# A change to a kernel

A Trainium2 kernel in raw Bass. Each change is traced through the code before it is run; then its result is given, and at the end why.

## The inputs

From the reference program:

~~~python
D_MODEL = 1024
BATCH = 1
SEQ = 512
DEPTH = 4
N_MIXERS = 3
HEAD_DIM = 64
N_HEADS = D_MODEL // HEAD_DIM
Q_BLOCK = 128
NSA_KV_GROUPS = 4
NSA_CMP_LEN = 32
NSA_CMP_STRIDE = 16
NSA_CMP_HIDDEN = 256
NSA_SEL_LEN = 64
NSA_TOP_N = 16
NSA_WINDOW = 512
NSA_IN_DIM = N_HEADS * HEAD_DIM + 6 * NSA_KV_GROUPS * HEAD_DIM + 3 * N_HEADS
SB_IN_DIM = 3 * N_HEADS * HEAD_DIM
SWA_KV_HEADS = 2
SWA_WINDOW = 128
SWA_IN_DIM = (N_HEADS + 2 * SWA_KV_HEADS) * HEAD_DIM
D_FF = 2816
CONV_WIDTH = 3
RMS_EPS = 1e-6
NEG_INF = -1e30
SEL_FORCE = 1e4
N_NSA_LAYERS = (DEPTH + 2) // 3
N_SB_LAYERS = (DEPTH + 1) // 3
N_SWA_LAYERS = DEPTH // 3
kernel_name = "hybrid_nsa_stickbreak_swasink_convffn"
_drawn_inputs = setup_inputs
def setup_inputs(seed: int = 0) -> dict:
    key = jax.random.key(seed)
    ks = jax.random.split(key, 20)
    f32 = jnp.float32
    hd = N_HEADS * HEAD_DIM
    def nrm(k, shape, fan_in):
        return jax.random.normal(k, shape, f32) * fan_in ** -0.5
    return {
        'x': jax.random.normal(ks[0], (BATCH, SEQ, D_MODEL), f32),
        'norm_g': 1.0 + 0.1 * jax.random.normal(ks[1], (DEPTH, 4, D_MODEL), f32),
        'nsa_w_in': nrm(ks[2], (N_NSA_LAYERS, D_MODEL, NSA_IN_DIM), D_MODEL),
        'nsa_cmp_pos': 0.1 * jax.random.normal(ks[3], (N_NSA_LAYERS, 2, NSA_CMP_LEN, HEAD_DIM), f32),
        'nsa_cmp_w1': nrm(ks[4], (N_NSA_LAYERS, 2, NSA_CMP_LEN * HEAD_DIM, NSA_CMP_HIDDEN), NSA_CMP_LEN * HEAD_DIM),
        'nsa_cmp_w2': nrm(ks[5], (N_NSA_LAYERS, 2, NSA_CMP_HIDDEN, HEAD_DIM), NSA_CMP_HIDDEN),
        'nsa_w_out': nrm(ks[6], (N_NSA_LAYERS, hd, D_MODEL), hd),
        'sb_w_in': nrm(ks[7], (N_SB_LAYERS, D_MODEL, SB_IN_DIM), D_MODEL),
        'sb_w_out': nrm(ks[8], (N_SB_LAYERS, hd, D_MODEL), hd),
        'swa_w_in': nrm(ks[9], (N_SWA_LAYERS, D_MODEL, SWA_IN_DIM), D_MODEL),
        'swa_sinks': 0.5 * jax.random.normal(ks[10], (N_SWA_LAYERS, N_HEADS), f32),
        'swa_w_out': nrm(ks[11], (N_SWA_LAYERS, hd, D_MODEL), hd),
        'ffn_w_up': nrm(ks[12], (DEPTH, D_MODEL, 2 * D_FF), D_MODEL),
        'ffn_conv_w': nrm(ks[13], (DEPTH, CONV_WIDTH, 2 * D_FF), CONV_WIDTH),
        'ffn_conv_b': 0.02 * jax.random.normal(ks[14], (DEPTH, 2 * D_FF), f32),
        'ffn_w_down': nrm(ks[15], (DEPTH, D_FF, D_MODEL), D_FF),
    }
def setup_inputs(seed=0):
    import zlib
    import numpy as np
    out = dict(_drawn_inputs(seed))
    spreads = {}
    factors = {}
    for name, (base, spread) in spreads.items():
        noise = np.random.default_rng([zlib.crc32(name.encode()), seed]).standard_normal(out[name].shape)
        drawn = base * np.exp(spread * noise) if base else spread * noise
        out[name] = jnp.asarray(drawn.astype(out[name].dtype))
    for name, factor in factors.items():
        out[name] = (out[name] * factor).astype(out[name].dtype)
    return out
~~~

## The kernel

This version passes the check below. Parts that the changes do not touch are left out, as marked.

~~~python
from contextlib import ExitStack
import numpy as np
import concourse.bass as bass
from concourse import mybir
F32 = mybir.dt.float32
F32R = mybir.dt.float32r
ALU = mybir.AluOpType
ACT = mybir.ActivationFunctionType
AX_X = mybir.AxisListType.X
P = 128
D = 1024
# ... lines 12 to 17 stand in the diff
G = 4
R = H // G
SG = 2
DFF = 2816
FC = DFF // P
CMP_LEN, CMP_STRIDE, CMP_HID = 32, 16, 256
# ... lines 24 to 29 left out
RING = 4
AHEAD = 3
UP_PANELS = FC // 2
UP_UNITS = 4 * UP_PANELS
DOWN_UNITS = FC
OUT_UNITS = 2 * DC // 2
# ... lines 36 to 42 left out
class Marks:
    def __init__(self, sem, start=0):
        self.sem, self.n, self.off, self.first = sem, start, None, start
    def then(self, ins):
        ins.then_inc(self.sem, 1)
        self.n += 1
        return self.n if self.off is None else self.off + self.n
# ... lines 50 to 59 left out
        self.kinds = kinds
        self.mix_u, self.out_u, self.up_u, self.down_u = [], [], [], []
        self.mix_p, self.out_p, self.up_p, self.down_p = [], [], [], []
# ... lines 63 to 79 left out
def hybrid_layers(nc, ins, out, kinds=KIND):
    plan = Plan(kinds)
    base0 = (nc.sbuf_base + 63) // 64 * 64
    with ExitStack() as ctx:
        def sem(name):
            return ctx.enter_context(nc.semaphore(name))
        K = 1024
        A_ = 96 * K
        T_ = 184 * K
        class Space:
            def __init__(self, start, end):
                self.at, self.end = start, end
            def __call__(self, name, shape, dt):
                size = int(np.prod(shape[1:])) * (2 if dt == mybir.dt.bfloat16 else 4)
                t = nc.alloc_sbuf_tensor_at(name, shape, dt, offset=base0 + self.at)
                self.at += (size + 31) // 32 * 32
                assert self.at <= self.end, (name, self.at, self.end)
                return t
        fixed = Space(0, A_)
        h = fixed("h", [P, DC, T], F32)
        xh = fixed("xh", [P, DC, T], F32R)
        xl = fixed("xl", [P, DC, T], F32R)
        w_raw = fixed("w_raw", [P, RING, 1024], F32)
        w_hi = fixed("w_hi", [P, RING, 1024], F32R)
        w_lo = fixed("w_lo", [P, RING, 1024], F32R)
        small = Space(T_, 208 * K - 128)
        ones = small("ones", [P, P], F32)
        norm_g = small("norm_g", [P, DEPTH * 4, DC], F32)
# ... lines 108 to 113 stand in the diff
        ffn_t = Space(t_start, t_start + 16 * K + 256)
        ident = Space(t_start + 16 * K + 256, small.end)("ident", [P, P], F32)
        xo = ffn_t("xo", [P, 4, T + 2], F32)
        cv = ffn_t("cv", [P, 4, T], F32)
        norm_t = Space(t_start, small.end)
        sq = norm_t("sq", [P, 4, T], F32)
        ss = norm_t("ss", [P, T], F32)
        rn = norm_t("rn", [P, T], F32)
        dh = norm_t("dh", [P, 2, T], F32)
        arena = Space(A_, T_)
        ah = arena("ah", [P, FC, T], F32R)
        al = arena("al", [P, FC, T], F32R)
        mix_u = Space(A_, T_)("mix_u", [P, DC, T], F32)
        ffn_u = Space(16 * K, 32 * K)("ffn_u", [P, DC, T], F32)
        psum = ctx.enter_context(nc.psum_tensor("psum", [P, 8, 512], F32))
        consts_landed = sem("consts_landed")
        conv_landed = sem("conv_landed")
        x_landed = [sem(f"x_landed{k}") for k in range(DC // 2)]
        raw_landed = [sem(f"raw_landed{k}") for k in range(RING)]
        hi_done = sem("hi_done")
        split_done = sem("split_done")
        bank_done = sem("bank_done")
        units_done = sem("units_done")
        evac_v = sem("evac_v")
        evac_s = sem("evac_s")
        ones_set = sem("ones_set")
        v_chain = sem("v_chain")
        s_chain = sem("s_chain")
        g_chain = sem("g_chain")
        sq_done = sem("sq_done")
# ... lines 144 to 151 stand in the diff
        sqh_done = sem("sqh_done")
        ssh_done = sem("ssh_done")
        rsum_done = sem("rsum_done")
        rsum_read = sem("rsum_read")
        rb_done = sem("rb_done")
        zeros_set = sem("zeros_set")
# ... lines 158 to 166 left out
        for kind in kinds:
# ... lines 168 to 170 left out
        def panel_free(pe, p, i=None, step=0):
            if p >= 2:
                pe.wait_ge(evac_v, at(i, step, v_after[p - 1]))
                if s_after[p - 1]:
                    pe.wait_ge(evac_s, s_after[p - 1])
        def bank(p, o):
            return psum[:, 4 * (p % 2) + o, :]
        def load_unit(sp, src, u, i=None):
            if u >= RING or i is not None:
                sp.wait_ge(split_done, at(i, 4, u - RING + 1))
            sp.dma_start(w_raw[:, u % RING, :], src).then_inc(raw_landed[u % RING], 16)
# ... lines 182 to 192 left out
        def split_hi(act, u, i=None):
            if u >= plan.units:
                return
            act.wait_ge(raw_landed[u % RING], at(i, 16, 16 * (u // RING + 1)))
            if u >= RING or i is not None:
                act.wait_ge(units_done, at(i, 4, u - RING + 1))
            nc.scalar.activation(w_hi[:, u % RING, :], w_raw[:, u % RING, :], ACT.Copy).then_inc(hi_done, 1)
        def split_lo(dve, u, i=None):
            if u >= plan.units:
                return
            dve.wait_ge(hi_done, at(i, 4, u + 1))
            nc.vector.tensor_tensor(w_lo[:, u % RING, :], w_raw[:, u % RING, :],
                                    w_hi[:, u % RING, :].bitcast(F32), ALU.subtract).then_inc(split_done, 1)
# ... lines 206 to 223 left out
        def unit_products(pe, p, u, xhi, xlo, first, last, i=None, between=None):
            pe.wait_ge(split_done, at(i, 4, u + 1))
            unit_matmuls(p, u, xhi, xlo, first, last, last, between)
        def unit_matmuls(p, u, xhi, xlo, first, last, by_bank, between=None):
            wh = w_hi[:, u % RING, :].rearrange("p (k o c) -> p k o c", k=2, c=P)
            wl = w_lo[:, u % RING, :].rearrange("p (k o c) -> p k o c", k=2, c=P)
            order = [(k, o) for o in range(4) for k in range(2)] if by_bank else [(k, o) for k in range(2) for o in range(4)]
            for k, o in order:
                if between and k == 0:
                    between(o)
                nc.tensor.matmul(bank(p, o), wh[:, k, o, :], xhi(k), start=(first and k == 0), stop=False)
                nc.tensor.matmul(bank(p, o), wl[:, k, o, :], xhi(k), start=False, stop=False)
                mm = nc.tensor.matmul(bank(p, o), wh[:, k, o, :], xlo(k), start=False, stop=(last and k == 1))
                if by_bank and k == 1 and o < 3:
                    mm.then_inc(bank_done, 1)
            mm.then_inc(units_done, 1)
        def first_panel(pe, p, u0, n):
            panel_free(pe, p)
            for j in range(4):
                u = u0 + j
                wh = w_hi[:, u % RING, :].rearrange("p (k o c) -> p k o c", k=2, c=P)
# ... lines 245 to 258 stand in the diff
            def sums_taken(o):
                if o == (2 if by_token else 3):
                    pe.wait_ge(rsum_read, n + 1)
            for j in range(4):
                pe.wait_ge(split_done, u0 + j + 1)
                unit_matmuls(p, u0 + j, lambda k: xh[:, 2 * j + k, :], lambda k: xl[:, 2 * j + k, :], j == 0, j == 3,
                             False) if j else first_by_bank(p, u0, sums_taken)
        def first_by_bank(p, u, before):
            wh = w_hi[:, u % RING, :].rearrange("p (k o c) -> p k o c", k=2, c=P)
            wl = w_lo[:, u % RING, :].rearrange("p (k o c) -> p k o c", k=2, c=P)
            for o in range(4):
                before(o)
                for k in range(2):
                    nc.tensor.matmul(bank(p, o), wh[:, k, o, :], xh[:, k, :], start=(k == 0), stop=False)
                    nc.tensor.matmul(bank(p, o), wl[:, k, o, :], xh[:, k, :], start=False, stop=False)
                    mm = nc.tensor.matmul(bank(p, o), wh[:, k, o, :], xl[:, k, :], start=False, stop=False)
            mm.then_inc(units_done, 1)
        def x_panel(pe, p, u0, n, i=None, step=0, turn=4, ready=None, output=False, before=None, between=None):
            panel_free(pe, p, i, step)
            for j in range(4):
# ... lines 279 to 282 left out
                pe.wait_ge(split_done, at(i, turn, pe_u + 1))
                unit_matmuls(p, pe_u, lambda k: xh[:, 2 * j + k, :], lambda k: xl[:, 2 * j + k, :], j == 0, j == 3,
                             output and j == 3, between if j == 3 else None)
        def pe_rsum(pe, n, p, by_token):
            pe.wait_ge(ssh_done, 8 * (n + 1))
            panel_free(pe, p)
            mm = nc.tensor.matmul(bank(p, 3), ones[:], ss[:], start=True, stop=True)
            if by_token:
                for t in range(TC):
                    mm = nc.tensor.matmul(bank(p, 2)[:, t:t + 1], ss[:, t * P:(t + 1) * P], ones[:, 0:1],
                                          start=(t == 0), stop=(t == TC - 1), skip_group_check=True)
            mm.then_inc(rsum_done, 1)
# ... lines 295 to 303 stand in the diff
        def pe_post(pe, s, p, o):
# ... lines 305 to 330 stand in the diff
            m = ch.then(nc.gpsimd.tensor_tensor(ss[:], sq[:, 0, :], sq[:, 1, :], ALU.add))
            pool.wait_ge(sq_done, 8 * s + 3)
            pool.wait_ge(g_chain, m)
            m = ch.then(nc.gpsimd.tensor_tensor(ss[:], ss[:], sq[:, 2, :], ALU.add))
            pool.wait_ge(sq_done, 8 * s + 4)
# ... lines 336 to 345 stand in the diff
                                               xh[:, c, :].bitcast(F32), ALU.mult, ALU.subtract).then_inc(x_ready, 1)
            if u is None:
                for c in range(DC):
                    dve.wait_ge(x_landed[c // 2], 16)
                    low(c)
# ... lines 351 to 384 stand in the diff
            for c in range(2, DC):
                pool.wait_ge(sqh_done, 8 * (s + 1) + c + 1)
                pool.wait_ge(ssh_done, 8 * (s + 1) + c)
                nc.gpsimd.tensor_tensor(ss[:], ss[:], sq[:, c % 4, :], ALU.add).then_inc(ssh_done, 1)
        def pe_ffn(pe, l, n):
            u0, p0 = plan.up_u[l], plan.up_p[l]
# ... lines 391 to 397 left out
            for half in range(2):
                d0, p = plan.down_u[l] + FC // 2 * half, plan.down_p[l] + half
                s = 2 * l + 1 if kinds[0] else l
                panel_free(pe, p)
                turns = (FC // 2 - 2) // 4
                def down_unit(k, i=None):
                    pe.wait_ge(a_ready, at(i, 8, FC * l + 2 * k + 2))
# ... lines 405 to 415 left out
        def act_ffn_panel(act, l, p, i, steps):
# ... lines 417 to 419 left out
            if 0 in steps:
                if i is None or p == 0:
                    act.wait_ge(conv_landed, 32 * (l + 1))
                for q in (0, 1, 2, 3):
# ... lines 424 to 426 left out
                    nc.scalar.activation(cv[:, o, :], xo[:, o, 2:T + 2], ACT.Identity, bias=conv_b[:, bass.ds(cc, 1)],
                                         scale=conv_w[:, 2, bass.ds(cc, 1)]).then_inc(tap_done, 1)
# ... lines 429 to 432 left out
            if 2 in steps:
                for a in range(2):
                    act.wait_ge(prod_done, n2 + (a + 1))
                    nc.scalar.activation(ah[:, bass.ds(col + a, 1), :], cv[:, 2 + a, :], ACT.Copy).then_inc(ah_done, 1)
        def dve_ffn_panel(dve, ch, l, p, i, steps):
# ... lines 438 to 441 left out
            if 0 in steps:
                dve.wait_ge(units_done, at(i, 8, plan.up_u[l] + 4 * (p + 1)))
                if l or p:
                    dve.wait_ge(conv_done, n4)
                for q in range(4):
# ... lines 447 to 449 left out
                    nc.vector.tensor_tensor(xo[:, o, 2:T + 2], bank(pp, o), rb[:], ALU.mult).then_inc(xo_done, 1)
                dve.wait_ge(xo_done, n4 + 4)
                dve.sem_inc(evac_v, 1)
            for a in range(2):
                if 1 + a in steps:
# ... lines 455 to 460 left out
                    for o, m in zip((a, 2 + a), marks):
                        cc = col + (a + FC * (o // 2))
                        dve.wait_ge(v_chain, m)
                        nc.vector.scalar_tensor_tensor(
                            cv[:, o, :], xo[:, o, 0:T], conv_w[:, 0, bass.ds(cc, 1)], cv[:, o, :], ALU.mult, ALU.add).then_inc(conv_done, 1)
# ... lines 466 to 470 left out
        def pool_ffn(pool, l):
            with pool.Fori(0, UP_PANELS) as i:
                for a in range(2):
                    pool.wait_ge(silu_done, i * 2 + (2 * UP_PANELS * l + a + 1))
                    pool.wait_ge(conv_done, i * 4 + (4 * UP_PANELS * l + 2 * a + 2))
                    nc.gpsimd.tensor_tensor(cv[:, 2 + a, :], cv[:, a, :], cv[:, 2 + a, :], ALU.mult).then_inc(prod_done, 1)
        def act_ffn(act, ch, l, n, s):
# ... lines 478 to 490 left out
            d0 = plan.down_u[l]
# ... lines 492 to 496 left out
        def split_hi8(act, u, i):
            act.wait_ge(raw_landed[u % RING], i * 32 + 16 * (u // RING + 1))
            act.wait_ge(units_done, i * 8 + (u - RING + 1))
            nc.scalar.activation(w_hi[:, u % RING, :], w_raw[:, u % RING, :], ACT.Copy).then_inc(hi_done, 1)
        def split_lo8(dve, u, i):
            dve.wait_ge(hi_done, i * 8 + (u + 1))
            nc.vector.tensor_tensor(w_lo[:, u % RING, :], w_raw[:, u % RING, :],
                                    w_hi[:, u % RING, :].bitcast(F32), ALU.subtract).then_inc(split_done, 1)
        def dve_ffn(dve, ch, l, n, s):
            u0 = plan.up_u[l]
# ... lines 507 to 512 left out
            with dve.Fori(0, (UP_PANELS - 1) // 2) as i:
                ch.enter(i, 8)
                for k in range(2):
                    for j in range(4):
                        c = u0 + 4 * (k + 1) + j + AHEAD
                        split_lo8(dve, c, i)
                        dve_ffn_panel(dve, ch, l, k, i, (j,))
            ch.leave((UP_PANELS - 1) // 2)
# ... lines 521 to 530 stand in the diff
        slopes = tail(2048, "slopes", [P, H])
        sinks = tail(2112, "sinks", [P, H])
        mins = tail(2176, "mins", [P, 32])
        rsums = tail(2304, "rsums", [P, 32])
        coef = tail(2432, "coef", [P, 2, TC])
        esink = tail(2720, "esink", [P, 2, TC])
        neg_sinks = tail(2752, "neg_sinks", [P, H])
        soft = Space(t_start, t_start + 16 * K + 256)
# ... lines 539 to 542 left out
        stats = Space(tb_at, soft.end)("stats", [P, 4, TC, H], F32)
        ns = Space(A_, T_)
# ... lines 545 to 662 left out
        def sp_mixer(sp, l, kind):
# ... lines 664 to 667 left out
            if l:
                sp.wait_ge(units_done, plan.mix_u[l])
            if kind == "nsa":
                for dst, src in ((gw, "nsa_gw"), (w2k, "nsa_w2k"), (w2v, "nsa_w2v"), (pos, "nsa_pos")):
                    sp.dma_start(dst[:], ins[src][j]).then_inc(mix_landed, 16)
                for dst, src in ((dcm, "dcm"), (seen, "seen"), (dist, "dist"), (slopes, "slopes"), (sinks, "sinks")):
                    sp.dma_start(dst[:], ins[src]).then_inc(mix_landed, 16)
# ... lines 675 to 685 left out
        def kv_panel(pe, p, us, js=range(4)):
            if 0 in js:
                panel_free(pe, p)
            for j in js:
                u = us[j]
                pe.wait_ge(split_done, u + 1)
                wh = w_hi[:, u % RING, :].rearrange("p (k c) -> p k c", k=2)
                wl = w_lo[:, u % RING, :].rearrange("p (k c) -> p k c", k=2)
                for k in range(2):
# ... lines 695 to 698 left out
                    for t in range(TC):
                        tok = slice(t * P, (t + 1) * P)
                        mm = three(bank(p, 2 + t // 2)[:, 256 * (t % 2):256 * (t % 2) + 256], xh[:, c, tok], xl[:, c, tok],
                                   wh[:, k, 256:512], wl[:, k, 256:512], c == 0 and t % 2 == 0, c == DC - 1,
                                   skip_group_check=True)
                mm.then_inc(units_done, 1)
        def act_k(act, l, b, c0, n_o, rep=1):
            for o in range(n_o):
                act.wait_ge(kt_done, kc_before[l] + c0 + o + 1)
                for a in range(2):
                    g = 2 * o + a
                    src = ktmp[64 * a:64 * a + 64, o, :].unsqueeze(1).to_broadcast([64, rep, T])
                    for e in (a, 1 - a):
                        nc.scalar.activation(kh[b][64 * e:64 * e + 64, g * rep:(g + 1) * rep, :], src, ACT.Copy).then_inc(kh_done, 1)
        def dve_k_low(dve, ch, l, b, c0, n_o, rep=1):
# ... lines 714 to 764 left out
        def pe_attention(pe, l, kind):
# ... lines 766 to 784 left out
            def turn(it, more):
# ... lines 786 to 793 left out
                def values(s):
# ... lines 795 to 799 left out
                    for j in range(nk):
                        mm = nc.tensor.matmul(psum[:, 6 + job % 2, i * DH:(i + 1) * DH], pt[:, s % 2, j * P:(j + 1) * P],
                                              vt[b][:, k0 + j, bass.ds(it * DH, DH)], start=(j == 0), stop=(j == nk - 1),
                                              skip_group_check=True)
# ... lines 804 to 816 left out
        def dve_attention(dve, ch, l, kind, late=None):
# ... lines 818 to 826 left out
            def biased(it, s):
# ... lines 828 to 835 left out
                bias = tb[:, r % 2, T - nk * P:T] if kind == "nsa" else tb[:, r % 2, 2 * P - nk * P:2 * P]
                c = 4 * job + i
                dve.sem_inc(v_passed, 1)
                x = nc.vector.tensor_tensor_reduce(out=sp_[:, s % 4, 0:nk * P], in0=psum[:, s % 4, 0:nk * P], in1=bias,
                                                   scale=1.0, scalar=3e38, op0=ALU.add, op1=ALU.min,
# ... lines 841 to 850 left out
            def turn(it, more):
                def output(job, steps):
# ... lines 853 to 868 left out
                    if 3 in steps:
# ... lines 870 to 873 left out
                        if kind == "nsa":
                            dve.wait_ge(oa_done, it * (n // 4) + (OM_FREE + oa0 + job - 1))
                            nc.vector.tensor_tensor(om[:, job % 2, :, :], bk, bc, ALU.mult).then_inc(om_done, 1)
                        else:
                            nc.vector.tensor_tensor(ot[:, :, bass.ds((it * R + r) * DH, DH)], bk, bc, ALU.mult).then_inc(om_done, 1)
# ... lines 879 to 911 left out
        def act_attention(act, l, kind, late=None):
# ... lines 913 to 916 left out
            def queries(it, r):
# ... lines 918 to 921 left out
                nc.scalar.activation(qs[s_, r % 2, :], qt[s_, bass.ds(it * 2 + r // 2, 1), :], ACT.Copy).then_inc(qh_done, 1)
            def turn(it, more):
                def exps(s):
# ... lines 925 to 931 left out
                    nc.scalar.activation(sp_[:, s % 4, 0:nk * P], sp_[:, s % 4, 0:nk * P], ACT.Exp, scale=-1.0,
                                         bias=mins[:, c:c + 1], accum_out=rsums[:, c:c + 1]).then_inc(exp_done, 1)
                    if kind == "swa" and i == 0:
                        act.wait_ge(om_done, it * (n // 4) + (OM_FREE + j0 + job - 1))
                        nc.scalar.activation(esink[:, job % 2, :], mins[:, 4 * job:4 * job + 4], ACT.Exp, scale=1.0,
                                             bias=esink_bias(it, r)).then_inc(es_done, 1)
                def copy(s):
# ... lines 939 to 941 left out
                    nc.scalar.activation(pt[:, 1, 0:nk * P], psum[:, 5, 0:nk * P], ACT.Copy).then_inc(pts_done, 1)
# ... lines 943 to 957 left out
        def pool_attention(pool, l, kind):
# ... lines 959 to 962 left out
            def table(it, r):
                if r >= 2:
                    pool.wait_ge(sm_done, it * n + (s0 + 4 * nb * (r - 1)))
                pool.sem_inc(g_passed, 1)
                nc.gpsimd.tensor_tensor(tb[:, r % 2, 0:w], dist[:, 0:w],
                                        slopes[:, bass.ds(it * R + r, 1)].to_broadcast([P, w]), ALU.mult).then_inc(tb_done, 1)
            def turn(it, more):
                def add(job):
# ... lines 971 to 975 left out
                    pool.sem_inc(g_passed, 1)
                    nc.gpsimd.tensor_tensor(dst, dst, om[:, job % 2, :, :], ALU.add).then_inc(oa_done, 1)
# ... lines 978 to 995 left out
        def act_turn_o(act, l, p):
            for c in range(DC):
                act.wait_ge(ott_done, 8 * l + c + 1)
                nc.scalar.activation(xh[:, c, :], bank(p + 1, c % 4), ACT.Copy).then_inc(oh_done, 1)
        def dve_turn_o(dve, l, p):
            for c in range(DC):
                dve.wait_ge(oh_done, 8 * l + c + 1)
                nc.vector.tensor_tensor(xl[:, c, :], bank(p + 1, c % 4), xh[:, c, :].bitcast(F32), ALU.subtract).then_inc(o_ready, 1)
        def pe_out(pe, l, src):
            p, u = plan.out_p[l], plan.out_u[l]
            def turn_next(j):
                if j in (1, 2):
                    pe_turn_o(pe, l, src, p, (2 * j + 2, 2 * j + 3))
            pe_turn_o(pe, l, src, p, range(4))
# ... lines 1010 to 1012 left out
        def act_out(act, l):
            u = plan.out_u[l]
            split_his(act, u, 6)
            act_squares(act, 2 * l, 0, plan.out_p[l], u + 4)
            split_his(act, u + 6, 2)
            act_squares(act, 2 * l, 1, plan.out_p[l] + 1, u + 8)
            split_hi(act, u + 8 + AHEAD)
# ... lines 1020 to 1029 stand in the diff
            first_panel(pe, p0, u0, n)
            pe_rsum(pe, n, p0 + 1, True)
            after_rsum(pe, p0 + 1, u0 + 4, n, True)
            panel_free(pe, A)
            pe.wait_ge(gw_ready, k + 1)
            for c in range(DC):
                mm = three(bank(A, 3)[0:48, :], gwh[:, c, :], gwl[:, c, :], xh[:, c, :], xl[:, c, :], c == 0, c == DC - 1)
            mm.then_inc(gate_sum, 1)
            def hidden(j):
# ... lines 1039 to 1041 left out
                pe.wait_ge(split_done, u + 1)
                for q in range(4):
                    m, cols = 4 * (j % 4) + q, slice(CMP_HID * q, CMP_HID * (q + 1))
# ... lines 1045 to 1048 left out
            def queries(j):
# ... lines 1050 to 1052 left out
                pe.wait_ge(split_done, u + 1)
# ... lines 1054 to 1058 left out
            def cmp_scores(half):
                for i in (2 * half, 2 * half + 1):
                    for hp in range(H // 2):
                        mm = nc.tensor.matmul(bank(C, i)[:, 2 * NB * hp:2 * NB * (hp + 1)], qt[:, hp, i * P:(i + 1) * P],
                                              ck[:, 2 * hp // R, :, :].rearrange("p a n -> p (a n)"), start=True, stop=True,
                                              skip_group_check=True)
# ... lines 1065 to 1139 left out
        def act_nsa(act, ch, l):
# ... lines 1141 to 1144 left out
            nc.scalar.activation(gwh[:], gw[:], ACT.Copy).then_inc(gw_hi, 1)
            split_his(act, u0 + 4, 2)
            for c in range(2):
                act.wait_ge(xcf_done, 2 * k + c + 1)
                nc.scalar.activation(xch[c][:], xcf[c][:], ACT.Copy).then_inc(xch_done, 1)
# ... lines 1150 to 1153 left out
            act.wait_ge(s_chain, m)
            act.sem_inc(gates_done, 1)
# ... lines 1156 to 1159 left out
            act.wait_ge(s_chain, m)
            act.sem_inc(evac_s, 1)
            act.sem_inc(hb_done, 1)
            nc.scalar.preload_act_table_set(LN_EXP)
            split_his(act, u0 + 19, 5)
            def exps(half):
                act.wait_ge(ca_done, 2 * k + half + 1)
                v = sp_[:, 2 * half:2 * half + 2, :]
                nc.scalar.activation(v, v, ACT.Exp, scale=-1.0).then_inc(ce_done, 1)
            def mixed(i):
# ... lines 1170 to 1172 left out
                act.wait_ge(s_chain, m)
                act.sem_inc(co_ready, 1)
# ... lines 1175 to 1188 left out
        def dve_nsa(dve, ch, l):
# ... lines 1190 to 1207 left out
            for c in range(2):
                for g in range(G):
                    for half in range(2):
                        src = strided(u2, c, g, 8 * half)
# ... lines 1212 to 1343 left out
        def act_swa(act, ch, l):
# ... lines 1345 to 1349 left out
            for t in range(TC):
                for g in range(SG):
                    src = bank(p0 + 1, 1)[:, t * P + g * DH:t * P + (g + 1) * DH]
# ... lines 1353 to 1459 left out
        def act_sb(act, ch, l):
# ... lines 1461 to 1464 left out
            def values(half):
                act.wait_ge(units_done, u0 + 20 + 4 * half)
                for t in range(TC):
                    m = ch.then(nc.scalar.activation(sv_t[:, t, 512 * half:512 * half + 512], bank(p0 + 4 + half, t), ACT.Copy,
                                                     scale=rt[:, t:t + 1]))
                act.wait_ge(s_chain, m)
                act.sem_inc(evac_s, 1)
                act.sem_inc(v_ready, 1)
# ... lines 1473 to 1476 left out
            def sigmoids(s):
# ... lines 1478 to 1480 left out
                nc.scalar.activation(keep[:, s % 4, :], psum[:, s % 4, :], ACT.Sigmoid, scale=-1.0).then_inc(keep_done, 1)
# ... lines 1482 to 1484 left out
            def copy(s):
# ... lines 1486 to 1488 left out
                nc.scalar.activation(wt[:, s % 4, :], psum[:, 4 + s % 2, :], ACT.Copy).then_inc(wt_done, 1)
            def output(c):
                act.wait_ge(spv_done, n0 + 10 * (c // 2) + 9 + c % 2)
                pair = so_t[:, :, 4 * (c // 2) * DH:4 * (c // 2 + 1) * DH].rearrange("p t (e q d) -> p e q t d", e=2, q=2)
                nc.scalar.activation(pair[:, :, c % 2, :, :], psum[:, 6 + c % 2, :].rearrange("p (e t d) -> p e t d", e=2, d=DH),
                                     ACT.Copy).then_inc(so_done, 1)
# ... lines 1495 to 1512 left out
        def dve_sb(dve, ch, l):
# ... lines 1514 to 1527 left out
            def sticks(s):
                buf, parts = left[2 * (0, 1, 0, 1, 2)[s // 2 % 5] + s % 2], sb_tile(s)
                dve.wait_ge(keep_done, n0 + s + 1)
                for q, (e, i, at_) in enumerate(parts):
                    n = (i + 1) * P
                    lo = at_ + q
# ... lines 1534 to 1536 left out
                dve.wait_ge(v_chain, m)
# ... lines 1538 to 1561 left out
        def _(sp):
            sp.dma_start(norm_g[:], ins["norm_g"]).then_inc(consts_landed, 16)
            sp.dma_start(ident[:], ins["ident"]).then_inc(consts_landed, 16)
            for k in range(DC // 2):
                sp.dma_start(h[:, 2 * k:2 * k + 2, :], ins["x"][:, 2 * k:2 * k + 2, :]).then_inc(x_landed[k], 16)
# ... lines 1567 to 1577 left out
            last = per * len(kinds) - 1
            for c in range(DC):
                sp.wait_ge(h_done, 8 * last + c + 1)
                sp.dma_start(out[:, c, :], h[:, c, :]).then_inc(out_landed, 16)
            sp.wait_ge(out_landed, 16 * DC)
        @block.tensor
        def _(pe):
            pe.sem_inc(pv_done, 1)
            pe.wait_ge(ones_set, 1)
# ... lines 1587 to 1591 left out
        def _(act):
            ch = Marks(s_chain)
            nc.scalar.preload_act_table_set(LN_EXP)
            act.wait_ge(ones_set, 1)
            act.wait_ge(consts_landed, 32)
            act_update(act, -1, 0, True)
            for l, kind in enumerate(kinds):
                last = l == len(kinds) - 1
                if kind:
                    act_mixer(act, ch, l, kind)
                    act_rn(act, ch, 2 * l, plan.out_p[l] + 1)
                    act_update(act, 2 * l, 4 * l + 2)
                s = per * l + per - 1
                act_ffn(act, ch, l, s, s)
                act_rn(act, ch, s, plan.down_p[l] + 1)
                if not last:
                    act_update(act, s, 4 * l + 4)
        @block.vector
        def _(dve):
# ... lines 1611 to 1626 stand in the diff
            pool.sem_inc(oa_done, OM_FREE)
            pool_h_squares(pool, -1)
            for l, kind in enumerate(kinds):
                last = l == len(kinds) - 1
                if kind:
                    pool_mixer(pool, ch, l, kind)
# ... lines 1633 to 1637 left out
                if not last:
# ... lines 1639 to 1642 left out
def layout(x, norm_g, nsa_w_in, nsa_cmp_pos, nsa_cmp_w1, nsa_cmp_w2, nsa_w_out, sb_w_in, sb_w_out,
# ... lines 1644 to 1692 left out
def kernel(**inputs):
# ... lines 1694 to 1699 left out
    ins = {k: nc.dram_tensor(k, v.shape, mybir.dt.from_np(v.dtype), kind="ExternalInput").ap() for k, v in arrays.items()}
# ... lines 1701 to 1705 left out
~~~

## The check

Each version is built for the chip and then run in the instruction-level simulator with its race detector on. The run must end, and the outputs must be finite and agree with the reference within bounds. A version can fail by a data race, a semaphore race, a deadlock, NaN or inf, wrong values, a read of memory that it has not written, or a refusal by the build. The simulator fills memory that was never written with NaN and refuses most reads of bytes that still belong to an earlier tile.

## Change 1, to the kernel above

~~~diff
--- before.py
+++ after.py
@@ -12,6 +12,7 @@
 T = 512
 DC = D // P
 TC = T // P
+TH = T // 2
 DEPTH = 4
 H = 16
 DH = 64
@@ -108,6 +109,7 @@
         conv_w = small("conv_w", [P, 3, 2 * FC], F32)
         conv_b = small("conv_b", [P, 2 * FC], F32)
         eps = small("eps", [P, 1], F32)
+        gg = small("gg", [P, 2 * DEPTH - 1], F32)
         rt = small("rt", [P, TC], F32)
         rb = small("rb", [P, T], F32)
         t_start = small.at
@@ -144,8 +146,11 @@
         ss_done = sem("ss_done")
         ssum_done = sem("ssum_done")
         r_done = sem("r_done")
+        sqa_done = sem("sqa_done")
+        hg_done = sem("hg_done")
+        xa_done = sem("xa_done")
+        gg_done = sem("gg_done")
         u_done = sem("u_done")
-        dh_done = sem("dh_done")
         h_done = sem("h_done")
         xh_done = sem("xh_done")
         x_ready = sem("x_ready")
@@ -245,14 +250,24 @@
                 wl = w_lo[:, u % RING, :].rearrange("p (k o c) -> p k o c", k=2, c=P)
                 for k in range(2):
                     c = 2 * j + k
-                    pe.wait_ge(xh_done, 8 * n + c + 1)
-                    pe.wait_ge(split_done, u + 1)
-                    for o in range(4):
-                        nc.tensor.matmul(bank(p, o), wh[:, k, o, :], xh[:, c, :], start=(c == 0), stop=False)
-                        nc.tensor.matmul(bank(p, o), wl[:, k, o, :], xh[:, c, :], start=False, stop=False)
+                    parts = [(0, T)] if c or n == 0 else [(0, TH), (TH, T)]
+                    for lo, hi in parts:
+                        if hi < T:
+                            pe.wait_ge(xa_done, n)
+                        else:
+                            pe.wait_ge(xh_done, 8 * n + c + 1)
+                        pe.wait_ge(split_done, u + 1)
+                        for o in range(4):
+                            if o == 3 and hi < T:
+                                pe.wait_ge(r_done, 2 * n)
+                            nc.tensor.matmul(bank(p, o)[:, lo:hi], wh[:, k, o, :], xh[:, c, lo:hi], start=(c == 0 and lo == 0), stop=False,
+                                             skip_group_check=True)
+                            nc.tensor.matmul(bank(p, o)[:, lo:hi], wl[:, k, o, :], xh[:, c, lo:hi], start=False, stop=False,
+                                             skip_group_check=True)
                     pe.wait_ge(x_ready, 8 * n + c + 1)
                     for o in range(4):
-                        mm = nc.tensor.matmul(bank(p, o), wh[:, k, o, :], xl[:, c, :], start=False, stop=(c == DC - 1))
+                        mm = nc.tensor.matmul(bank(p, o), wh[:, k, o, :], xl[:, c, :], start=False, stop=(c == DC - 1),
+                                              skip_group_check=True)
                 mm.then_inc(units_done, 1)
         def after_rsum(pe, p, u0, n, by_token):
             panel_free(pe, p)
@@ -295,9 +310,9 @@
         def act_rb(act, ch, n, p, by_token):
             act.wait_ge(rsum_done, n + 1)
             if by_token:
-                act.wait_ge(s_chain, ch.then(nc.scalar.activation(rt[:], bank(p, 2)[:, 0:TC], ACT.Ln, bias=eps[:], scale=1.0 / D)))
+                act.wait_ge(s_chain, ch.then(nc.scalar.activation(rt[:], bank(p, 2)[:, 0:TC], ACT.Ln, bias=eps[:])))
                 nc.scalar.activation(rt[:], rt[:], ACT.Exp, scale=-0.5)
-            a = nc.scalar.activation(rb[:], bank(p, 3), ACT.Ln, bias=eps[:], scale=1.0 / D)
+            a = nc.scalar.activation(rb[:], bank(p, 3), ACT.Ln, bias=eps[:])
             a.then_inc(rsum_read, 1)
             act.wait_ge(rsum_read, n + 1)
             nc.scalar.activation(rb[:], rb[:], ACT.Exp, scale=-0.5).then_inc(rb_done, 1)
@@ -305,26 +320,39 @@
             if o == 2:
                 panel_free(pe, p + 1)
                 pe.wait_ge(ss_done, s + 1)
-                nc.tensor.matmul(bank(p + 1, 3), ones[:], ss[:], start=True, stop=False)
+                for a in range(2):
+                    nc.tensor.matmul(mean_half(p, a), ones[:], ss[:, TH * a:TH * a + TH], start=True, stop=False)
             for c in ((), (), (0,), (1,), (2, 3))[o]:
-                pe.wait_ge(sq_done, 8 * s + 5 + c)
-                mm = nc.tensor.matmul(bank(p + 1, 3), ones[:], sq[:, c, :], start=False, stop=(c == 3))
-            if o == 4:
-                mm.then_inc(ssum_done, 1)
+                for a in range(2):
+                    if c == 3 and a == 0:
+                        pe.wait_ge(sqa_done, s + 1)
+                    else:
+                        pe.wait_ge(sq_done, 8 * s + 5 + c)
+                    mm = nc.tensor.matmul(mean_half(p, a), ones[:], sq[:, c, TH * a:TH * a + TH], start=False, stop=(c == 3))
+                    if c == 3:
+                        mm.then_inc(ssum_done, 1)
+        def mean_half(p, a):
+            return bank(p + 1, 2 + a)[:, 0:TH]
         def act_squares(act, s, half, p, u_end):
             if half:
                 act.wait_ge(ss_done, s + 1)
+                if s < 2 * len(kinds) - 1:
+                    nc.scalar.activation(dh[:, 1, :], h[:, 0, :], ACT.Copy, scale=norm_g[:, 2 * s + 2, 0:1]).then_inc(hg_done, 1)
             for o in range(4):
                 if o < 3:
                     act.wait_ge(bank_done, 6 * s + 3 * half + o + 1)
                 else:
                     act.wait_ge(units_done, u_end)
-                nc.scalar.activation(sq[:, o, :], bank(p, o), ACT.Square).then_inc(sq_done, 1)
-        def dve_take_u(dve, s, p, half, u):
+                if half and o == 3:
+                    nc.scalar.activation(sq[:, 3, 0:TH], bank(p, 3)[:, 0:TH], ACT.Square).then_inc(sqa_done, 1)
+                    nc.scalar.activation(sq[:, 3, TH:T], bank(p, 3)[:, TH:T], ACT.Square).then_inc(sq_done, 1)
+                else:
+                    nc.scalar.activation(sq[:, o, :], bank(p, o), ACT.Square).then_inc(sq_done, 1)
+        def dve_take_u(dve, s, p, u):
             for o in range(4):
-                dve.wait_ge(sq_done, 8 * s + 4 * half + o + 1)
-                nc.vector.tensor_copy(u[:, 4 * half + o, :], bank(p, o)).then_inc(u_done, 1)
-            dve.wait_ge(u_done, 8 * s + 4 * half + 4)
+                dve.wait_ge(sq_done, 8 * s + o + 1)
+                nc.vector.tensor_copy(u[:, o, :], bank(p, o)).then_inc(u_done, 1)
+            dve.wait_ge(u_done, 4 * s + 4)
             dve.sem_inc(evac_v, 1)
         def pool_sum_squares(pool, ch, s):
             pool.wait_ge(sq_done, 8 * s + 2)
@@ -336,10 +364,12 @@
             pool.wait_ge(g_chain, m)
             nc.gpsimd.tensor_tensor(ss[:], ss[:], sq[:, 3, :], ALU.add).then_inc(ss_done, 1)
         def act_rn(act, ch, s, p):
-            act.wait_ge(ssum_done, s + 1)
-            act.wait_ge(s_chain, ch.then(nc.scalar.activation(rn[:], bank(p + 1, 3), ACT.Ln, bias=eps[:], scale=1.0 / D)))
-            nc.scalar.activation(rn[:], rn[:], ACT.Exp, scale=-0.5).then_inc(r_done, 1)
-        def dve_update(dve, s, u, g_post, g_pre):
+            for a in range(2):
+                half = slice(TH * a, TH * a + TH)
+                act.wait_ge(ssum_done, 2 * s + a + 1)
+                act.wait_ge(s_chain, ch.then(nc.scalar.activation(rn[:, half], mean_half(p, a), ACT.Ln, bias=eps[:])))
+                nc.scalar.activation(rn[:, half], rn[:, half], ACT.Exp, scale=-0.5).then_inc(r_done, 1)
+        def dve_update(dve, ch, s, u, p, u_split, g_post, g_pre):
             def low(c):
                 dve.wait_ge(xh_done, 8 * (s + 1) + c + 1)
                 nc.vector.scalar_tensor_tensor(xl[:, c, :], h[:, c, :], norm_g[:, g_pre, c:c + 1],
@@ -351,34 +381,71 @@
                     if c % 2:
                         split_lo(dve, c // 2)
                 return
-            dve.wait_ge(r_done, s + 1)
-            for c in range(DC):
-                if c >= 2:
-                    dve.wait_ge(h_done, 8 * s + c - 1)
-                nc.vector.scalar_tensor_tensor(dh[:, c % 2, :], u[:, c, :], norm_g[:, g_post, c:c + 1],
-                                               rn[:], ALU.mult, ALU.mult).then_inc(dh_done, 1)
-                if c and g_pre is not None:
-                    dve.wait_ge(h_done, 8 * s + c)
-                    low(c - 1)
-                dve.wait_ge(dh_done, 8 * s + c + 1)
-                nc.vector.tensor_tensor(h[:, c, :], h[:, c, :], dh[:, c % 2, :], ALU.add).then_inc(h_done, 1)
-            if g_pre is not None:
+            def update(c):
+                if c < 4:
+                    src, d = u[:, c, :], dh[:, c % 2, :]
+                else:
+                    src = d = bank(p, c - 4)
+                dve.wait_ge(v_chain, ch.then(nc.vector.scalar_tensor_tensor(d, src, norm_g[:, g_post, c:c + 1], rn[:], ALU.mult, ALU.mult)))
+                nc.vector.tensor_tensor(h[:, c, :], h[:, c, :], d, ALU.add).then_inc(h_done, 1)
+            for a in range(2):
+                half = slice(TH * a, TH * a + TH)
+                dve.wait_ge(r_done, 2 * s + a + 1)
+                if g_pre is not None:
+                    dve.wait_ge(v_chain, ch.then(nc.vector.scalar_tensor_tensor(dh[:, 0, half], u[:, 0, half], gg[:, s:s + 1], rn[:, half],
+                                                                                ALU.mult, ALU.mult)))
+                    dve.wait_ge(hg_done, s + 1)
+                    x = nc.vector.tensor_tensor(xh[:, 0, half], dh[:, 0, half], dh[:, 1, half], ALU.add)
+                    if a == 0:
+                        x.then_inc(xa_done, 1)
+                    else:
+                        x.then_inc(xh_done, 1)
+            if g_pre is None:
+                for c in range(DC):
+                    if c >= 2:
+                        dve.wait_ge(h_done, 8 * s + c - 1)
+                    update(c)
                 dve.wait_ge(h_done, 8 * s + DC)
-                low(DC - 1)
+                dve.sem_inc(evac_v, 1)
+                return
+            dve.wait_ge(xh_done, 8 * (s + 1) + 1)
+            update(1)
+            update(0)
+            dve.wait_ge(h_done, 8 * s + 2)
+            low(0)
+            low(1)
+            for c in range(2, DC):
+                update(c)
+                if c == 4:
+                    split_lo(dve, u_split)
+                dve.wait_ge(h_done, 8 * s + c + 1)
+                low(c)
+            dve.sem_inc(evac_v, 1)
         def act_update(act, s, g_pre, first_units=False):
-            for c in range(DC):
-                if s < 0:
-                    act.wait_ge(x_landed[c // 2], 16)
-                else:
-                    act.wait_ge(h_done, 8 * s + c + 1)
+            def high(c):
                 nc.scalar.activation(xh[:, c, :], h[:, c, :], ACT.Copy, scale=norm_g[:, g_pre, c:c + 1]).then_inc(xh_done, 1)
+            def square(c):
                 if c >= 4:
                     act.wait_ge(ssh_done, 8 * (s + 1) + c - 3)
-                elif s >= 0:
-                    act.wait_ge(ssum_done, s + 1)
                 nc.scalar.activation(sq[:, c % 4, :], h[:, c, :], ACT.Square).then_inc(sqh_done, 1)
-                if first_units and c % 2:
-                    split_hi(act, c // 2)
+            if s < 0:
+                for c in range(DC):
+                    act.wait_ge(x_landed[c // 2], 16)
+                    high(c)
+                    square(c)
+                    if first_units and c % 2:
+                        split_hi(act, c // 2)
+                return
+            act.wait_ge(xh_done, 8 * (s + 1) + 1)
+            act.wait_ge(h_done, 8 * s + 1)
+            high(1)
+            act.wait_ge(h_done, 8 * s + 2)
+            square(0)
+            square(1)
+            for c in range(2, DC):
+                act.wait_ge(h_done, 8 * s + c + 1)
+                high(c)
+                square(c)
         def pool_h_squares(pool, s):
             pool.wait_ge(sqh_done, 8 * (s + 1) + 4)
             nc.gpsimd.tensor_tensor(ss[:], sq[:, 0, :], sq[:, 1, :], ALU.add).then_inc(ssh_done, 2)
@@ -521,10 +588,8 @@
             dve_ffn_panel(dve, ch, l, UP_PANELS - 1, None, (0, 1, 2, 3))
             d0 = plan.down_u[l]
             split_los(dve, d0, FC // 2 + 2)
-            dve_take_u(dve, s, plan.down_p[l], 0, ffn_u)
+            dve_take_u(dve, s, plan.down_p[l], ffn_u)
             split_los(dve, d0 + FC // 2 + 2, FC // 2 - 2)
-            dve_take_u(dve, s, plan.down_p[l] + 1, 1, ffn_u)
-            split_lo(dve, d0 + FC + AHEAD)
         def tail(off, name, shape, dt=F32):
             return Space(t_start + 16 * K + 256 + 512 + off, small.end)(name, shape, dt)
         dist = tail(0, "dist", [P, T])
@@ -1020,10 +1085,8 @@
         def dve_out(dve, l):
             u = plan.out_u[l]
             split_los(dve, u, 6)
-            dve_take_u(dve, 2 * l, plan.out_p[l], 0, mix_u)
+            dve_take_u(dve, 2 * l, plan.out_p[l], mix_u)
             split_los(dve, u + 6, 2)
-            dve_take_u(dve, 2 * l, plan.out_p[l] + 1, 1, mix_u)
-            split_lo(dve, u + 8 + AHEAD)
         def pe_nsa(pe, l):
             k, n, u0, p0 = nsa_before[l], 2 * l, plan.mix_u[l], plan.mix_p[l]
             A, B, S, C, W = p0 + 2, p0 + 3, p0 + 4, p0 + 5, p0 + 6
@@ -1611,16 +1674,20 @@
             ch = Marks(v_chain)
             dve.sem_inc(om_done, OM_FREE)
             nc.vector.memset(eps[:], EPS)
-            nc.vector.memset(ones[:], 1.0).then_inc(ones_set, 1)
-            dve_update(dve, -1, None, None, 0)
+            nc.vector.memset(ones[:], 1.0 / D).then_inc(ones_set, 1)
+            dve.wait_ge(consts_landed, 32)
+            nc.vector.tensor_tensor(gg[:], norm_g[:, 1:15:2, 0:1].rearrange("p s o -> p (s o)"),
+                                    norm_g[:, 2:16:2, 0:1].rearrange("p s o -> p (s o)"), ALU.mult).then_inc(gg_done, 1)
+            dve.wait_ge(gg_done, 1)
+            dve_update(dve, ch, -1, None, None, None, None, 0)
             for l, kind in enumerate(kinds):
                 last = l == len(kinds) - 1
                 if kind:
                     dve_mixer(dve, ch, l, kind)
-                    dve_update(dve, 2 * l, mix_u, 4 * l + 1, 4 * l + 2)
+                    dve_update(dve, ch, 2 * l, mix_u, plan.out_p[l] + 1, plan.up_u[l] + AHEAD, 4 * l + 1, 4 * l + 2)
                 s = per * l + per - 1
                 dve_ffn(dve, ch, l, s, s)
-                dve_update(dve, s, ffn_u, 4 * l + 3, None if last else 4 * l + 4)
+                dve_update(dve, ch, s, ffn_u, plan.down_p[l] + 1, plan.down_u[l] + FC + AHEAD, 4 * l + 3, None if last else 4 * l + 4)
         @block.gpsimd
         def _(pool):
             ch = Marks(g_chain)
~~~

### Trace

1. Hunks, in order.
- `TH = 256`; `gg` [P, 7] is added before `rt`, moving `t_start`.
- Semaphores `sqa_done`, `hg_done`, `xa_done`, `gg_done` come; `dh_done` goes.
- `first_panel`: chunk 0 is multiplied in two token halves for n > 0.
- `act_rb`: `scale=1.0 / D` goes, and `ones` becomes 1/D.
- `pe_post`, `act_rn`: the mean is split over banks 2 and 3 of panel p+1; `ssum_done` and `r_done` count 2 per norm.
- `act_squares`: writes `dh[:, 1, :]`, and splits the square of bank 3.
- `dve_take_u`: only half 0; u chunks 4..7 stay in PSUM.
- `dve_update`, `act_update`: `xh[:, 0]` comes from DVE, chunk 1 is updated before chunk 0, `evac_v` moves to the end.
- `dve_ffn`, `dve_out`: second take and last `split_lo` go, the latter into `dve_update`.
- Vector block: wait on `consts_landed`, `gg` product, new arguments.

2. Space. `small` starts at 188416: ones 512, norm_g 512, conv_w 528→544, conv_b 352→352 (2*22*4 = 176→192 by the printed shape [P, 44]), eps 32, gg 28→32, rt 32, rb 2048. The conv_b figure is 192, so the sum is 3904 and `t_start` = 192320. The furthest printed tail is `neg_sinks`: 192320 + 16384 + 256 + 512 + 2752 + 64 = 212288, under 212864. It fits.

3. `gg`. `norm_g[:, 1:15:2]` picks 1,3,..,13 and `2:16:2` picks 2,4,..,14: seven each. Update s uses g_post 2s+1 and g_pre 2s+2 (s=0: 1,2; s=1: 3,4; s=6: 13,14), so `gg[:, s:s + 1]` matches. The operands landed by `consts_landed` 32, and `gg_done` is waited.

4. Mean scaling. `ones` 1/D gives the mean in `mean_half` and `pe_rsum`, and each printed Ln drops its scale. Other uses of `ones` in omitted lines cannot be seen.

5. Do the halves of `first_panel` keep their accumulation bits? n=1, c=0: `start` is true at lo=0 for the `wh` product alone, which clears the bits of the whole 2 KiB bank; columns 256..511 then have clear bits, and the lo=256 product with start=False overwrites. The Trainium skill's PSUM page states this rule. Later products add. Sound.

6. In the nsa, swa and up panels p0 is the post panel plus 1, so the means are in `bank(p0, 2)` and `bank(p0, 3)`. Bank 2 is written after `xa_done` >= n, which follows DVE's wait on `r_done` 2s+1, itself after ACT's chained Ln. Bank 3 in the first half waits `r_done` 2n = 2s+2. In those panels banks 0 and 1 fall under `panel_free`, which half 0's take satisfies. Ordered.

7. Squares. Half 1 gives `sq_done` four increments (o=0,1,2 and the upper half of 3), reaching 8s+8; `sqa_done` reaches s+1. PE's waits at c=3 use sqa for a=0 and 8s+8 for a=1. ACT has passed `ssum_done` 2s+2 in `act_rn` before `square(0)` rewrites `sq`, so the removed wait in `act_update` is covered.

8. Is `dh[:, 1]` free when ACT writes it in half 1? It spans t_start+14336..16384, and `cv[:, 3]` spans +14368..16416. ACT by then has seen the end of down panel 0, all of whose units waited `a_ready`, up to 22 chunks, so the last `cv` reads are over. For s >= 1 `h[:, 0]` was finished in the preceding update, whose eight `h_done` ACT waited; for s=0 ACT had waited `x_landed`. The mixers' scratch there is partly unprinted, but out panel 0 needs all attention output.

9. `xh_done` now has two incrementers. DVE had waited 8(s+1) in the previous `low(7)`, adds one, and ACT waits 8(s+1)+1 before adding. `h_done` 8s+1 is chunk 1 and `high(1)` reads it; 8s+2 is chunk 0. No ambiguous wait.

10. Panel p's banks in the update: `scalar_tensor_tensor` takes one PSUM tensor, `rn` is SBUF, and the fp32 write to PSUM is legal. ACT's squares of them precede `r_done`. PE works in the other parity until `evac_v`, which follows `h_done` 8s+8. The number and order of `evac_v` increments stay at two per norm.

11. Does the moved `split_lo` deadlock? At c == 4 it needs hi of `up_u + 3`, which `act_out` issues before `act_rn`. PE waits for it only at j=3. Chunks 1..3 come before without it. No cycle. On the last update, the index lies past the last unit, so its omission loses nothing.

12. Now the new write of `xh[:, 0, half]`: what else lives there? `h` takes [P, 8, 512] fp32 = 16384 bytes at 0, so `xh` is 16K..32K. `ffn_u = Space(16 * K, 32 * K)("ffn_u", [P, DC, T], F32)` is the same range: `ffn_u[:, c]` and `xh[:, c]` are identical bytes. `mix_u` sits at 96K and is apart.

13. Order for s=1 (first FFN, l=0, `u` = `ffn_u`): for a=0, `dh[:, 0, 0:256]` = u·gg·rn, then `xh[:, 0, 0:256]` is written, destroying `u[:, 0, 0:256]`; a=1 does the same for 256..511. Then `update(1)`, whose `u[:, 1]` is intact because `high(1)` waits `h_done`. Then `update(0)` has `src = u[:, c, :]`, i.e. `u[:, 0, :]`, which now holds xh chunk 0. Before the change, `xh[:, c]` was written only after `h_done` for chunk c, hence after u was consumed; the new early write loses that.

14. Effect: h[0] gets g_post·rn·xh0 rather than g_post·rn·u0. `low(0)` then subtracts xh0 from g·(wrong h0), so xh+xl carries the wrong h as well. The error is of the order of the update itself in 128 of 1024 channels, at s=1, 3 and 5, and flows to the output. All values are finite and written.

15. Does that overlap also count as a race? The clobbering write and the later read are both on DVE, with `dve.wait_ge(xh_done, 8 * (s + 1) + 1)` between them. PE only reads `xh[:, 0]` then. It is ordered, so the detector has nothing here. For s=0, 2, 4, 6 `mix_u` is unaffected.

16. Weighing: semaphore counts, banks and space hold on the printed lines. The overwrite of `ffn_u[:, 0]` by `xh[:, 0]` before `update(0)` is certain on every schedule and should give a finished run with finite, wrong outputs. An unseen reader of `ones` would only add to this.

Verdict before the run: it gives wrong values (chance of passing: 3 in 100).

### Result

The version read memory that it had not written, or went out of bounds.

~~~text
RuntimeError: Attempt to read data for sbuf tensor ffn_u_73 (id: 30) accessed memory that's potentially conflicting with
  - xh_50 (line 95, 
~~~

## Trying a fix

Steps 12 and 13 found it: `ffn_u_73` (id 30), the tensor read, shares bytes with `xh_50` (line 95), where the cut message stops. A repair must keep chunk 0's early write off live u; `ffn_u` now needs four chunks, so `xh`'s upper half suits it.

~~~diff
--- before.py
+++ after.py
@@ -127,5 +127,5 @@
         al = arena("al", [P, FC, T], F32R)
         mix_u = Space(A_, T_)("mix_u", [P, DC, T], F32)
-        ffn_u = Space(16 * K, 32 * K)("ffn_u", [P, DC, T], F32)
+        ffn_u = Space(24 * K, 32 * K)("ffn_u", [P, 4, T], F32)
         psum = ctx.enter_context(nc.psum_tensor("psum", [P, 8, 512], F32))
         consts_landed = sem("consts_landed")
~~~

Chunk c of `ffn_u` now lies on `xh[:, 4 + c, :]`, which `high(4 + c)` writes only after `h_done` 8s+c+5, past `update(c)`. The four chunks take exactly 8192 bytes, and the first take comes after the up panels have read `xh`. `mix_u` needs no change. What remains is a second fault hidden in omitted lines, such as another use of `ones` or of the norm scratch; that keeps some doubt. Chance of passing: 85 in 100.

The patched version passed the check.

The run passes with the one-line patch, so `ffn_u` at 24K..32K clears the refusal and no further fault shows in the simulator; the patched version was not run on a chip. It cures the fault, adds no wait and gives up nothing of the change. The forecast's doubt about omitted users of `ones` and of the norm scratch is not borne out. `mix_u` keeps four chunks that are no longer used, which does no harm.

## Why change 1 failed

Two tensors on the same bytes are safe only while every read of what was written through one name comes before the next write through the other. Before the change, ACT wrote `xh[:, c, :]` only after `act.wait_ge(h_done, 8 * s + c + 1)`, when chunk c of `ffn_u` had been consumed. The message names the pair of tensors but no instruction: by the code it is likely the read in `update(0)`.

A chip would be harmed (not run): by the code, the overwrite is in program order and `update(0)` would use xh values.

The trace in hindsight. Steps 12 and 13 hold and decide the case, and the verdict that the version fails was right. The forecast missed the kind of failure. Step 14 says "All values are finite and written", and step 15 asks only whether the overlap is a data race. Both treat the bytes as plain memory. The stated check also refuses most reads of bytes that another tensor has taken. `ffn_u` and `xh` are separate allocations made by `nc.alloc_sbuf_tensor_at`, so the read through the name `ffn_u` meets that refusal before any output is compared. Step 16 expects "a finished run with finite, wrong outputs", which is false: the read is refused and the run stops there.

Step 2 first lists conv_b as 352 bytes and then corrects it; [P, 44] fp32 is 176 bytes, padded to 192, and 192320 stands.

To carry over. When a change writes a tensor earlier, list the tensors placed on the same bytes and find the last read through each other name. If such a read now follows the write, this simulator, which refuses most reads of bytes that still belong to another tensor, is likely to refuse it before any wrong value is compared.
